# A change to a kernel

A Trainium2 kernel in Tile for eight cores. Each change is traced through the code before it is run; then its result is given, and at the end why.

## The reference

~~~python
import jax, jax.numpy as jnp
from jax import lax
import numpy as np
D_MODEL = 2048
BATCH = 1
SEQ = 512
DEPTH = 1
FOX_HEAD_DIM = 128
FOX_WIDTH = D_MODEL // 2
FOX_HEADS = FOX_WIDTH // FOX_HEAD_DIM
RWKV_HEAD_DIM = 64
RWKV_WIDTH = D_MODEL // 2
RWKV_HEADS = RWKV_WIDTH // RWKV_HEAD_DIM
DECAY_LORA = max(32, int(round(D_MODEL ** 0.5 * 1.8 / 32)) * 32)
AAA_LORA = max(32, int(round(D_MODEL ** 0.5 * 1.8 / 32)) * 32)
Q_BLOCK = 128
RMS_EPS = 1e-6
GN_EPS = 64e-5
L2_EPS = 1e-12
FOX_SIZES = (FOX_WIDTH, FOX_WIDTH, FOX_WIDTH, FOX_WIDTH, FOX_HEADS)
RWKV_SIZES = (RWKV_WIDTH, RWKV_WIDTH, RWKV_WIDTH, RWKV_WIDTH, DECAY_LORA, AAA_LORA)
FOX_COLS = sum(FOX_SIZES)
RWKV_COLS = sum(RWKV_SIZES)
IN_COLS = FOX_COLS + RWKV_COLS + 2 * D_MODEL
kernel_name = "fox_rwkv7_gated_parallel_hybrid"
def _split(u, sizes):
    idx = [int(i) for i in np.cumsum(sizes)[:-1]]
    return jnp.split(u, idx, axis=-1)
def _rmsnorm(x, g):
    xf = x.astype(jnp.float32)
    y = xf * lax.rsqrt(jnp.mean(xf * xf, axis=-1, keepdims=True) + RMS_EPS)
    return (y * g.astype(jnp.float32)).astype(x.dtype)
def _token_shift(u, mu):
    prev = jnp.pad(u, ((0, 0), (1, 0), (0, 0)))[:, :-1]
    return u + (prev - u) * mu
def _fox_attention(q, k, v, log_f):
    c = jnp.cumsum(log_f, axis=-1)
    T = q.shape[2]
    scale = FOX_HEAD_DIM ** -0.5
    outs = []
    for i in range(T // Q_BLOCK):
        s0, e = i * Q_BLOCK, (i + 1) * Q_BLOCK
        qb, kb, vb = q[:, :, s0:e], k[:, :, :e], v[:, :, :e]
        logits = (jnp.einsum('bhqd,bhkd->bhqk', qb, kb) * scale
                  + c[:, :, s0:e, None] - c[:, :, None, :e])
        causal = jnp.arange(e)[None, :] <= jnp.arange(s0, e)[:, None]
        logits = jnp.where(causal, logits, -jnp.inf)
        p = jax.nn.softmax(logits, axis=-1)
        outs.append(jnp.einsum('bhqk,bhkd->bhqd', p, vb))
    return jnp.concatenate(outs, axis=2)
def _rwkv7_scan(r, decay, k, v, kk, b):
    B, T, H, N = r.shape
    S0 = jnp.zeros((B, H, N, N), jnp.float32)
    xs = tuple(jnp.moveaxis(t, 1, 0) for t in (r, decay, k, v, kk, b))
    def step(S, inp):
        r_t, w_t, k_t, v_t, kk_t, b_t = inp
        sa = jnp.einsum('bhvk,bhk->bhv', S, -kk_t)
        S = (S * w_t[:, :, None, :] + sa[..., None] * b_t[:, :, None, :]
             + v_t[..., None] * k_t[:, :, None, :])
        y = jnp.einsum('bhvk,bhk->bhv', S, r_t)
        return S, y
    _, ys = lax.scan(step, S0, xs)
    return jnp.moveaxis(ys, 0, 1)
def _hybrid_layer(x, norm_gain, w_in, fox_forget_bias, rwkv_shift_mix, rwkv_w0, rwkv_w2,
                  rwkv_a0, rwkv_a2, rwkv_k_k, rwkv_k_a, rwkv_r_k, rwkv_ln_w, rwkv_ln_b,
                  w_proj_fox, w_proj_rwkv, w_out):
    B, T, _ = x.shape
    f32 = jnp.float32
    h = _rmsnorm(x, norm_gain)
    u = h @ w_in
    u_fox, u_rwkv, g_a, g_b = _split(u, (FOX_COLS, RWKV_COLS, D_MODEL, D_MODEL))
    q, k, v, z_a, f_logit = _split(u_fox.astype(f32), FOX_SIZES)
    to_heads = lambda t: t.reshape(B, T, FOX_HEADS, FOX_HEAD_DIM).transpose(0, 2, 1, 3)
    log_f = jax.nn.log_sigmoid(f_logit + fox_forget_bias.astype(f32)).transpose(0, 2, 1)
    o_a = _fox_attention(to_heads(q), to_heads(k), to_heads(v), log_f)
    o_a = o_a.transpose(0, 2, 1, 3).reshape(B, T, FOX_WIDTH) * jax.nn.silu(z_a)
    u_rwkv = _token_shift(u_rwkv.astype(f32), rwkv_shift_mix.astype(f32))
    r, kr, vr, z_b, w_down, a_down = _split(u_rwkv, RWKV_SIZES)
    w = -jax.nn.softplus(-(rwkv_w0.astype(f32) + jnp.tanh(w_down) @ rwkv_w2.astype(f32))) - 0.5
    decay = jnp.exp(-jnp.exp(w))
    a = jax.nn.sigmoid(rwkv_a0.astype(f32) + a_down @ rwkv_a2.astype(f32))
    heads = lambda t: t.reshape(B, T, RWKV_HEADS, RWKV_HEAD_DIM)
    kk = heads(kr * rwkv_k_k.astype(f32))
    kk = kk / jnp.maximum(jnp.sqrt(jnp.sum(kk * kk, axis=-1, keepdims=True)), L2_EPS)
    kr = kr * (1.0 + (a - 1.0) * rwkv_k_a.astype(f32))
    rh, kh, vh, ah = heads(r), heads(kr), heads(vr), heads(a)
    y = _rwkv7_scan(rh, heads(decay), kh, vh, kk, kk * ah)
    mu = jnp.mean(y, axis=-1, keepdims=True)
    var = jnp.mean(jnp.square(y - mu), axis=-1, keepdims=True)
    y = ((y - mu) * lax.rsqrt(var + GN_EPS)).reshape(B, T, RWKV_WIDTH)
    y = y * rwkv_ln_w.astype(f32) + rwkv_ln_b.astype(f32)
    bonus = jnp.sum(rh * kh * rwkv_r_k.astype(f32), axis=-1, keepdims=True) * vh
    o_b = (y + bonus.reshape(B, T, RWKV_WIDTH)) * jax.nn.silu(z_b)
    o_a = o_a.astype(x.dtype) @ w_proj_fox
    o_b = o_b.astype(x.dtype) @ w_proj_rwkv
    m = jax.nn.sigmoid(g_a) * o_a + jax.nn.sigmoid(g_b) * o_b
    return x + m @ w_out
def setup_float32(seed: int = 0) -> dict:
    key = jax.random.key(0)
    ks = jax.random.split(key, 20)
    n = jax.random.normal
    L, D = DEPTH, D_MODEL
    return {
        "x": n(ks[0], (BATCH, SEQ, D), jnp.float32),
        "norm_gain": 1.0 + 0.05 * n(ks[1], (L, D), jnp.float32),
        "w_in": n(ks[2], (L, D, IN_COLS), jnp.float32) * D ** -0.5,
        "fox_forget_bias": 3.0 + 0.5 * n(ks[3], (L, FOX_HEADS), jnp.float32),
        "rwkv_shift_mix": jax.random.uniform(ks[4], (L, RWKV_COLS), jnp.float32),
        "rwkv_w0": jax.random.uniform(ks[5], (L, RWKV_WIDTH), jnp.float32, -6.5, -1.5),
        "rwkv_w2": n(ks[6], (L, DECAY_LORA, RWKV_WIDTH), jnp.float32) * 0.5 * DECAY_LORA ** -0.5,
        "rwkv_a0": 0.1 * n(ks[7], (L, RWKV_WIDTH), jnp.float32),
        "rwkv_a2": n(ks[8], (L, AAA_LORA, RWKV_WIDTH), jnp.float32) * AAA_LORA ** -0.5,
        "rwkv_k_k": 0.85 + 0.05 * n(ks[9], (L, RWKV_WIDTH), jnp.float32),
        "rwkv_k_a": 1.0 + 0.05 * n(ks[10], (L, RWKV_WIDTH), jnp.float32),
        "rwkv_r_k": -0.04 + 0.02 * n(ks[11], (L, RWKV_HEADS, RWKV_HEAD_DIM), jnp.float32),
        "rwkv_ln_w": 1.0 + 0.05 * n(ks[12], (L, RWKV_WIDTH), jnp.float32),
        "rwkv_ln_b": 0.02 * n(ks[13], (L, RWKV_WIDTH), jnp.float32),
        "w_proj_fox": n(ks[14], (L, FOX_WIDTH, D), jnp.float32) * FOX_WIDTH ** -0.5,
        "w_proj_rwkv": n(ks[15], (L, RWKV_WIDTH, D), jnp.float32) * RWKV_WIDTH ** -0.5,
        "w_out": n(ks[16], (L, D, D), jnp.float32) * D ** -0.5,
        "final_norm_gain": 1.0 + 0.05 * n(ks[17], (D,), jnp.float32),
    }
def reference_float32(x, norm_gain, w_in, fox_forget_bias, rwkv_shift_mix, rwkv_w0, rwkv_w2,
              rwkv_a0, rwkv_a2, rwkv_k_k, rwkv_k_a, rwkv_r_k, rwkv_ln_w, rwkv_ln_b,
              w_proj_fox, w_proj_rwkv, w_out, final_norm_gain):
    h = x
    for l in range(DEPTH):
        h = _hybrid_layer(h, norm_gain[l], w_in[l], fox_forget_bias[l], rwkv_shift_mix[l],
                          rwkv_w0[l], rwkv_w2[l], rwkv_a0[l], rwkv_a2[l], rwkv_k_k[l],
                          rwkv_k_a[l], rwkv_r_k[l], rwkv_ln_w[l], rwkv_ln_b[l],
                          w_proj_fox[l], w_proj_rwkv[l], w_out[l])
    return _rmsnorm(h, final_norm_gain)
_drawn_inputs = setup_float32
def setup_float32(seed=0):
    import zlib
    import numpy as np
    out = dict(_drawn_inputs(seed))
    spreads = {}
    factors = {'rwkv_w2': 8.0,
     'rwkv_a0': 6.271,
     'rwkv_k_k': 4.531,
     'rwkv_k_a': 4.337,
     'rwkv_r_k': 4.888,
     'rwkv_ln_w': 4.73,
     'rwkv_ln_b': 8.0}
    for name, (base, spread) in spreads.items():
        noise = np.random.default_rng([zlib.crc32(name.encode()), seed]).standard_normal(out[name].shape)
        drawn = base * np.exp(spread * noise) if base else spread * noise
        out[name] = __import__('jax').numpy.asarray(drawn.astype(out[name].dtype))
    for name, factor in factors.items():
        out[name] = (out[name] * factor).astype(out[name].dtype)
    return out
def setup_inputs():
    return {k: jnp.asarray(v).astype(jnp.bfloat16) for k, v in setup_float32(0).items()}
def reference(**inputs):
    out = reference_float32(**{k: v.astype(jnp.float32) for k, v in inputs.items()})
    return jax.tree.map(lambda v: v.astype(jnp.bfloat16), out)
~~~

## The kernel

This version passes the check below. Parts that the changes do not touch are left out, as marked.

~~~python
import math
from concourse import mybir
import concourse.bass as bass
BF = mybir.dt.bfloat16
F32 = mybir.dt.float32
ACT = mybir.ActivationFunctionType
ALU = mybir.AluOpType
AX = mybir.AxisListType
C8 = ("core_a", "core_b", "hbm")
GROUPS = [list(range(8))]
P = 128
T = 512
D = 2048
FOXW = 1024
RB = 4104
GA = 4104 + 4288
GB = GA + 2048
CDEC = math.exp(-0.5)
SHARE = {'cbn': 'ls', 'qT': 'Em', 'kT': 'rnh', 'fth': 'kk', 'fzs': 'shk', 'yT': 'kkr', 'dW': 'kkr', 'ysq': 'sq', 'yz': 'b', 'y2': 'av', 'thz': 'thw', 'rk': 'fa', 'bv': 'tha', 'zw': 'shwd', 'bz': 'shad', 'm0': 'sq', 'm1': 'b', 'm2': 'av', 'm3': 'kkr', 'nPQ': 'sg', 'yo0': 'w_ga', 'yo1': 'w_gb', 'KX': 'xn', 'xs': 'xh', 'RhT': 'LT0', 'S': 'LT1', 'w_o': 'w_kr', 'w_pfr': 'w_vz'}
def input_shard_spec():
    v = (None, C8)
    return {
        "fox_forget_bias": v,
        "rwkv_w0": v, "rwkv_a0": v, "rwkv_k_k": v, "rwkv_k_a": v,
        "rwkv_ln_w": v, "rwkv_ln_b": v,
        "rwkv_r_k": (None, C8, None),
        "rwkv_w2": (None, None, C8), "rwkv_a2": (None, None, C8),
        "w_proj_fox": (None, None, C8), "w_proj_rwkv": (None, None, C8),
        "w_out": (None, None, C8),
        "final_norm_gain": (C8,),
    }
def kernel(tc, ins, outs):
    nc = tc.nc
    V = nc.vector
# ... lines 35 to 38 left out
    with tc.sbuf_pool(name="const", bufs=1) as cp, tc.sbuf_pool(name="act", bufs=1) as ap, tc.sbuf_pool(name="tmp", bufs=2) as tp, \
            tc.psum_pool(name="pu", bufs=2) as pu, tc.psum_pool(name="pw", bufs=4) as pw, \
            tc.psum_pool(name="ph", bufs=1) as ph:
        def at(shape, dt, name):
            return ap.tile(list(shape), dt, name=name, tag=SHARE.get(name, name))
        def psu(shape=(P, 512), dt=F32):
            return pu.tile(list(shape), dt, name="u", tag="u")
        def psw(shape=(P, 512), dt=F32):
            return pw.tile(list(shape), dt, name="w", tag="w")
        dep = mybir.DependencyInfo(mybir.DependencyClass.Sync, mybir.DependencyReason.DATA)
        prg = cp.tile([16, P], BF, name="prg")
        nc.sync.dma_start(out=prg[:], in_=ins["norm_gain"][0].rearrange("(k p) -> k p", p=P))
        xh = at([P, 1024], BF, "xh")
        for hf in range(2):
            nc.sync.dma_start(out=xh[64 * hf:64 * hf + 64, :], in_=x[bass.ds(spid * 64, 64), 1024 * hf:1024 * hf + 1024])
        hT = at([P, 4, 4, 8, 64], BF, "hT")
        lor = at([96, 2, T], BF, "lor")
        oa_all = at([P, 8, T], BF, "oa_all")
        ob_all = [at([P, 8, 256], BF, f"ob_all{j}") for j in range(2)]
        w_fvf = at([P, 16, 154], BF, "w_fvf")
        w_fq = at([P, 16, P], BF, "w_fq")
        w_fk = at([P, 16, P], BF, "w_fk")
        w_fz = at([P, 16, P], BF, "w_fz")
        mall = [w[:].rearrange("p a b -> p (a b)")[:, 0:2048].rearrange("p (r f) -> p r f", r=8) for w in (w_fq, w_fk, w_fz, w_fvf)]
        rcvs = [at([P, 8, 260], BF, f"rcv{t}")[:] for t in range(4)]
        shared = [hT[:], lor[:], oa_all[:], ob_all[0][:], ob_all[1][:]] + mall + rcvs
        cm = tc.collective(replica_groups=GROUPS, shared_outs=shared, sems=16)
        cc = cm.__enter__()
        nsem = [0]
        def send(dst, src, pat="R p f -> S p R f"):
            i = nsem[0]
            nsem[0] += 1
            inc = cc.remote_dma_broadcast_einops(dst, src, remote_sem=cc.sems[i], repeat=pat)
            cc.wait_inc(cc.sems[i], inc, acquire=[dst])
        chain = []
        def queued(inst, lag=2):
            if len(chain) >= lag:
                tc.add_manual_dep(inst.ins, chain[-lag].ins.name, dep, reason="bounded load queue")
            chain.append(inst)
        def wcols(t, col, n, dyn=None, pieces=1, free=False):
            for j in range(pieces):
                kk = 16 // pieces
                rows = win[j * kk * P:(j + 1) * kk * P]
                src = rows[:, bass.ds(spid * (n if dyn is None else dyn) + col, n)]
                with nc.allow_non_contiguous_dma(reason="narrow column slices"):
                    d_ = nc.sync.dma_start(out=t[:, j * kk:(j + 1) * kk, :], in_=src.rearrange("(k p) c -> p k c", p=P))
                    if not free:
                        queued(d_)
        wkr = at([P, 2, 16, P], BF, "w_kr")
        wvz = at([P, 2, 16, P], BF, "w_vz")
        w_k, w_r, w_v, w_zb = wkr[:, 0], wkr[:, 1], wvz[:, 0], wvz[:, 1]
        w_ga = at([P, 16, 256], BF, "w_ga")
        w_gb = at([P, 16, 256], BF, "w_gb")
        wcols(w_fvf[:, :, 0:P], 2048, P, free=True)
        wcols(w_fvf[:, :, 129:141], RB + 4096, 12, free=True)
        wcols(w_fvf[:, :, 141:153], RB + 4192, 12, free=True)
        wcols(w_fvf[:, :, P:P + 1], 4096, 1, free=True)
        prm = cp.tile([16, P], BF, name="prm")
        V.memset(prm[:], 0.0)
        mu = ins["rwkv_shift_mix"]
        w2 = at([96, P], BF, "w2")
        a2 = at([96, P], BF, "a2")
        fb = cp.tile([P, 1], BF, name="fb")
        fgb = cp.tile([P, 256], BF, name="fgb")
# ... lines 103 to 113 left out
        ident = cp.tile([P, P], BF, name="ident")
# ... lines 115 to 117 left out
        mhalf = cp.tile([P, 8], F32, name="mhalf")
        V.memset(mhalf[:], -0.5)
        warm = tp.tile([P, 8], F32, name="warm")
        nc.scalar.activation(warm[:], mhalf[:], ACT.Square)
        pairm = cp.tile([P, P], F32, name="pairm")
        V.memset(pairm[:], 0.0)
        for i0 in range(2):
            for j0 in range(2):
                nc.vector.tensor_copy(pairm[64 * i0:64 * i0 + 64, 64 * j0:64 * j0 + 64], ident[64 * i0:64 * i0 + 64, 64 * i0:64 * i0 + 64])
        def sel(t, pattern, op, base, cm, fill=0.0):
            nc.gpsimd.affine_select(out=t, in_=t, pattern=pattern, compare_op=op, fill=fill, base=base,
                                    channel_multiplier=cm)
        pgs = psw((P, 16), BF)
        nc.tensor.transpose(pgs[:], prg[:], ident[0:16, 0:16])
        gc = cp.tile([P, 16], F32, name="gc")
        nc.vector.tensor_copy(gc[:], pgs[:])
        xn = at([P, 1024], BF, "xn")
        ss = tp.tile([P, 1], F32, name="ss")
        nc.scalar.activation(xn[:], xh[:], ACT.Square, accum_out=ss[:])
        pss0 = psw((P, 1))
        nc.tensor.matmul(pss0[:], lhsT=pairm[:], rhs=ss[:], start=True, stop=True)
        ms = tp.tile([P, 1], F32, name="ms")
        nc.vector.tensor_scalar(out=ms[:], in0=pss0[:], scalar1=1.0 / D, scalar2=1e-6, op0=ALU.mult, op1=ALU.add)
        rs = tp.tile([P, 1], F32, name="rs")
        nc.gpsimd.tensor_tensor(out=rs[:], in0=ms[:], in1=mhalf[:, 0:1], op=ALU.pow)
        nc.vector.tensor_scalar(out=xn[:], in0=xh[:], scalar1=rs[:], scalar2=None, op0=ALU.mult)
        hs = at([P, 4, 2, 2, 64], BF, "hs")
        for g in range(4):
            pt = psw((P, 2, P), BF)
            for j in range(2):
                nc.tensor.transpose(pt[:, j, :], xn[:, (2 * g + j) * P:(2 * g + j + 1) * P], ident[:])
# ... lines 149 to 152 left out
            else:
                for j in range(2):
                    kb = 2 * g + j
                    for hf in range(2):
                        nc.scalar.activation(hs[:, g, j, hf], pt[:, j, 64 * hf:64 * hf + 64], ACT.Copy,
                                             scale=gc[:, kb + 8 * hf:kb + 8 * hf + 1])
            send(hT[:, g], hs[:, g].rearrange("p a b t -> p (a b) t"), "R p k t -> S p k R t")
        KORD = [(g, j, hf) for g in range(4) for j in range(2) for hf in range(2)]
        def kidx(q):
            return 2 * q[0] + q[1] + 8 * q[2]
        def hrhs(q):
            return hT[:, q[0], 2 * q[1] + q[2]].rearrange("p r t -> p (r t)")
        def ones(shape, name, v=1.0, dt=BF):
            t = cp.tile(list(shape), dt, name=name)
            V.memset(t[:], v)
            return t
# ... lines 169 to 171 left out
        LEV = [2, 4, 8, 16, 32]
# ... lines 173 to 179 left out
        m_ui = cp.tile([P, P], BF, name="m_ui")
        V.tensor_copy(m_ui[:], bd[:])
        sel(m_ui[:], [[1, P]], ALU.is_ge, 0, -1)
        m_su = cp.tile([P, P], BF, name="m_su")
# ... lines 184 to 195 left out
        bd64 = cp.tile([P, P], BF, name="bd64")
        V.tensor_scalar(out=bd64[:], in0=bd[:], scalar1=1.0 / 64, scalar2=None, op0=ALU.mult)
        cmat = cp.tile([P, P], BF, name="cmat")
        V.tensor_sub(cmat[:], ident[:], bd64[:])
        m_nsu = cp.tile([P, P], BF, name="m_nsu")
        V.tensor_scalar(out=m_nsu[:], in0=m_su[:], scalar1=-1.0, scalar2=None, op0=ALU.mult)
        rst = ones([P, 8, 64], "rst", 1.0)
        V.memset(rst[:, :, 0:1], 0.0)
        i2 = cp.tile([P, 64], BF, name="i2")
# ... lines 205 to 208 left out
        for s in LEV:
            nb = 64 // s
            idh = ident[:].rearrange("p (n two s) -> p n two s", two=2, s=s)
            mxd[s] = cp.tile([P, nb, s], BF, name=f"mxd{s}")
            V.tensor_tensor(out=mxd[s][:], in0=mx[s][:].unsqueeze(2).to_broadcast([P, nb, s]), in1=idh[:, :, 0, :], op=ALU.max)
            for h in range(2):
                t = cp.tile([P, 512], BF, name=f"xz{s}_{h}")
# ... lines 216 to 218 left out
        m2ti = cp.tile([P, P], BF, name="m2ti")
        V.tensor_add(m2ti[:], m2t[:].rearrange("p a b -> p (a b)"), ident[:])
        gtbd = ones([P, 8, P], "gtbd", 0.0)
        E = at([P, 8, 65], BF, "E")
        V.memset(E[:, :, 0:1], 1.0)
        eps6 = ones([P, 1], "eps6", 1e-6, F32)
        nc.scalar.copy(wkr[0:1, 0, 0, 0:1], hs[0:1, 3, 0, 1, 0:1])
        wcols(w_k, RB + 1024, P, pieces=2)
        wcols(w_r, RB, P, pieces=2)
        wcols(w_v, RB + 2048, P, pieces=2)
        wcols(w_zb, RB + 3072, P, pieces=2)
        wcols(w_fq, 0, P, pieces=2)
        wcols(w_fk, 1024, P, pieces=2)
        wcols(w_fz, 3072, P, pieces=2)
        wcols(w_ga, GA, 256, pieces=2)
        wcols(w_gb, GB, 256, pieces=2)
        w_pfr = at([P, 2, 8, 256], BF, "w_pfr")
        w_pf, w_pr = w_pfr[:, 0], w_pfr[:, 1]
        queued(nc.sync.dma_start(out=w_pf, in_=ins["w_proj_fox"][0].rearrange("(k p) c -> p k c", p=P)))
        queued(nc.sync.dma_start(out=w_pr, in_=ins["w_proj_rwkv"][0].rearrange("(k p) c -> p k c", p=P)))
        w_o = at([P, 16, 256], BF, "w_o")
        queued(nc.sync.dma_start(out=w_o[:], in_=ins["w_out"][0].rearrange("(k p) c -> p k c", p=P)))
        ld_(out=fgb[:], in_=ins["final_norm_gain"][:].partition_broadcast(P))
        xs = at([P, 4, 256], BF, "xs")
        queued(nc.sync.dma_start(out=xs[:], in_=x[:, bass.ds(spid * 256, 256)].rearrange("(t p) c -> p t c", p=P)))
        def proj(w, m=P, c0=0, mid=None, at_=9):
            ps = psu()
            for i, q in enumerate(KORD):
                if i == at_ and mid is not None:
                    mid()
                nc.tensor.matmul(ps[0:m, :], lhsT=w[:, kidx(q), c0:c0 + m], rhs=hrhs(q), start=(i == 0), stop=(i == 15))
            return ps
        def shifted(ps, j, name, m=P, dt=BF):
            t1 = tp.tile([P, 520], BF, name="t1", bufs=3)
            V.memset(t1[:, 0:1], 0.0)
            nc.scalar.activation(t1[0:m, 1:513], ps[0:m, :], ACT.Identity, scale=pc[0:m, 23 + j:24 + j])
            o = at([P, T], dt, "sh" + name)
            nc.vector.scalar_tensor_tensor(out=o[0:m, :], in0=ps[0:m, :], scalar=omu[0:m, j:j + 1],
                                           in1=t1[0:m, 0:512], op0=ALU.mult, op1=ALU.add)
            return o
        def bt(name, dt=BF, shape=(P, T)):
            return at(shape, dt, name)
# ... lines 261 to 284 left out
        pc = cp.tile([P, 32], F32, name="pc")
        nc.vector.tensor_copy(pc[:, 16:32], pps[:])
        w0h = cp.tile([P, 2], F32, name="w0h")
        nc.vector.tensor_scalar(out=w0h[:], in0=pc[:, 16:18], scalar1=0.5, scalar2=None, op0=ALU.mult)
        kah = cp.tile([P, 2], F32, name="kah")
        nc.vector.tensor_scalar(out=kah[:, 0:1], in0=pc[:, 19:20], scalar1=0.5, scalar2=None, op0=ALU.mult)
        nc.vector.tensor_scalar(out=kah[:, 1:2], in0=pc[:, 19:20], scalar1=-0.5, scalar2=1.0, op0=ALU.mult, op1=ALU.add)
        omu = cp.tile([P, 6], F32, name="omu")
        nc.vector.tensor_scalar(out=omu[:], in0=pc[:, 23:29], scalar1=-1.0, scalar2=1.0, op0=ALU.mult, op1=ALU.add)
        rkbd = cp.tile([P, P], BF, name="rkbd")
# ... lines 295 to 303 left out
        V.scalar_tensor_tensor(out=lf[:], in0=fl[:], scalar=0.0, in1=fln[:], op0=ALU.min, op1=ALU.subtract)
        lfs = [bt(f"lfs{j}", BF, shape=(P, 4)) for j in range(3)]
        rem = bt("rem", F32, shape=(P, 4))
        V.tensor_scalar(out=rem[:], in0=lf[:], scalar1=-1.0, scalar2=None, op0=ALU.mult)
# ... lines 308 to 314 left out
        V.tensor_scalar(out=kkr[:], in0=ks[:], scalar1=pc[:, 18:19], scalar2=None, op0=ALU.mult)
# ... lines 316 to 322 left out
        V.tensor_scalar(out=ssm[:], in0=pss[:], scalar1=1e-24, scalar2=None, op0=ALU.max)
# ... lines 324 to 339 left out
        V.tensor_scalar(out=ld, in0=sg[:], scalar1=-CDEC / 2, scalar2=-CDEC / 2, op0=ALU.mult, op1=ALU.add)
# ... lines 341 to 347 left out
        for bk in range(4):
            for j in range(3):
                nc.tensor.matmul(pc_b[:, bk, :], lhsT=lfs[j][:, bk:bk + 1].to_broadcast([P, P]), rhs=ut[:, 0, :],
                                 start=(j == 0), stop=(j == 2))
        pof = psw((P, 4))
        for j in range(3):
            nc.tensor.matmul(pof[:], lhsT=ut[:, 1, :], rhs=lfs[j][:], start=(j == 0), stop=(j == 2))
        off = bt("off", F32, shape=(P, 4))
        V.tensor_tensor_scan(off[:], ut[:, 1, 0:4], pof[:], 0.0, ALU.mult, ALU.add)
        cbn = bt("cbn", F32, shape=(P, 4, P))
        nc.scalar.activation(cbn[:, 0, :], pc_b[:, 0, :], ACT.Copy)
        for bk in range(1, 4):
            nc.scalar.activation(cbn[:, bk, :], pc_b[:, bk, :], ACT.Identity, bias=off[:, bk - 1:bk])
        rnh = bt("rnh", BF, shape=(P, 4, 2, 64))
        V.tensor_copy(rnh[:], rnf[:].unsqueeze(3).to_broadcast([P, 4, 2, 64]))
        rn = psw((P, 4, P))
        def rn_mm():
            for p in range(4):
                nc.tensor.matmul(rn[:, p, :], lhsT=rnh[:, p].rearrange("p h k -> p (h k)"), rhs=ident[:], start=True, stop=True)
# ... lines 367 to 370 left out
        av = bt("av")
        V.tensor_scalar(out=av[:], in0=tha[:], scalar1=0.5, scalar2=0.5, op0=ALU.mult, op1=ALU.add)
        fa = bt("fa")
        V.tensor_scalar(out=fa[:], in0=tha[:], scalar1=kah[:, 0:1], scalar2=kah[:, 1:2], op0=ALU.mult, op1=ALU.add)
        kp = bt("kp")
        nc.gpsimd.tensor_mul(kp[:], ks[:], fa[:])
        b = bt("b")
        V.tensor_mul(b[:], kk[:], av[:])
        def c8(t):
            return t[:].rearrange("p (a b) -> p a b", b=64)
        WC = E[:, :, 64:65].to_broadcast([P, 8, 64])
        kt = bt("kt")
        V.tensor_tensor(out=c8(kt), in0=c8(kk), in1=E[:, :, 0:64], op=ALU.mult)
# ... lines 384 to 392 left out
        V.tensor_tensor(out=c8(rt), in0=c8(rr), in1=E[:, :, 1:65], op=ALU.mult)
        def gram(l, r, h, alloc=psw):
            ps = alloc((P, 4, P))
            for p in range(4):
                nc.tensor.matmul(ps[:, p, :], lhsT=l[64 * h:64 * h + 64, p * P:(p + 1) * P],
                                 rhs=r[64 * h:64 * h + 64, p * P:(p + 1) * P], start=True, stop=True)
            return ps
        def mb(m):
            return m.unsqueeze(1).to_broadcast([P, 4, P])
        idb = mb(ident[:])
        LT, Dm, DT = [], [], []
        GB1 = at([P, 4, 4, P], BF, "GB1")
        GB2 = at([P, 4, 4, P], BF, "GB2")
        pg = {}
        def first_grams():
            for h in range(2):
                pg[h, 0] = gram(btl, kt, h)
                pg[h, 1] = gram(kt, btl, h)
        ps_fq = proj(w_fq, mid=first_grams, at_=11)
        msched.__exit__(None, None, None)
        qT = bt("qT")
        nc.scalar.activation(qT[:], ps_fq[:], ACT.Copy, scale=P ** -0.5)
        for h in range(2):
            ps = pg[h, 0]
            lt = bt(f"LT{h}", shape=(P, 4, P))
            V.tensor_tensor(out=lt[:], in0=ps[:], in1=mb(m_nsu[:]), op=ALU.mult)
            V.tensor_tensor(out=lt[:], in0=lt[:], in1=idb, op=ALU.add)
            LT.append(lt)
            dt_ = GB2[:, 2 + h]
            V.tensor_tensor(out=dt_, in0=lt[:], in1=mb(m2ti[:]), op=ALU.mult)
            ps = pg[h, 1]
            d = GB2[:, h]
            V.tensor_tensor(out=d, in0=ps[:], in1=mb(m2[:].rearrange("p a b -> p (a b)")), op=ALU.mult)
            V.tensor_tensor(out=d, in0=d, in1=idb, op=ALU.add)
            Dm.append(d)
            DT.append(dt_)
        KX = bt("KX", shape=(P, 4, 2, P))
        Vt = bt("Vt", shape=(P, 4, P))
# ... lines 431 to 434 left out
        def pss_(shape=(P, 512), dt=F32):
            sidx[0] += 1
            return ph.tile(list(shape), dt, name="side", tag=f"hg{sidx[0] % 2}")
        def ttr(src):
            ps = pss_((P, 4, P), BF)
            for p in range(4):
                nc.tensor.transpose(ps[:, p, :], src[:, p * P:(p + 1) * P], ident[:])
            return ps
        def side_t(src, dst, eng):
            ps = ttr(src)
            if dst is KX:
                nc.scalar.activation(KX[:, :, :, 0:64], ps[:].rearrange("q a (h k) -> q a h k", h=2), ACT.Copy)
            elif eng == "v":
                V.tensor_copy(dst[:], ps[:])
            else:
                nc.scalar.activation(dst[:], ps[:], ACT.Copy)
        def side_g(dct, l, r, m, t, h):
            ps = gram(l, r, h, pss_)
            nc.scalar.activation(t, ps[:], ACT.Copy)
            nc.gpsimd.tensor_tensor(out=t, in0=t, in1=mb(m[:]), op=ALU.mult)
            dct[h] = t
        def side_kv():
            ps = pss_((P, 4, 2, 64))
            for p in range(4):
                for h in range(2):
                    nc.tensor.matmul(ps[:, p, h, :], lhsT=BmT[h][:, p, :], rhs=Vt[:, p, 64 * h:64 * h + 64], start=True, stop=True)
            nc.scalar.activation(KX[:, :, :, 64:128], ps[:], ACT.Copy)
        sides = {
            2: [lambda h=h: side_g(BmT, ktl, kt, m_su, GB1[:, 2 * h], h) for h in range(2)] + [lambda: side_t(vr, Vt, "v")],
# ... lines 464 to 468 left out
        for s in LEV:
            nb = 64 // s
            def half(t, j, p=None):
                if p is None:
                    return t.rearrange("q (n two s) -> q n two s", two=2, s=s)[:, :, j, :]
                return t[:, p * P:(p + 1) * P].rearrange("q (n two s) -> q n two s", two=2, s=s)[:, :, j, :]
            pd = {}
            for h in range(2):
                fD = Dm[h].rearrange("q a b -> q (a b)")
                X = xz[s, h]
                ps = psw((P, 4, nb, s))
                for p in range(4):
                    nc.tensor.matmul(ps[:, p], lhsT=LT[h][:, p, :], rhs=half(fD, 0, p), start=True, stop=True)
                V.tensor_tensor(out=X[:].rearrange("q (a n two s) -> q a n two s", a=4, two=2, s=s)[:, :, :, 0, :], in0=ps[:],
                                in1=mxd[s][:].unsqueeze(1).to_broadcast([P, 4, nb, s]), op=ALU.mult)
            for h in range(2):
                fD = Dm[h].rearrange("q a b -> q (a b)")
                fDT = DT[h].rearrange("q a b -> q (a b)")
                X = xz[s, h]
                pd = psw((P, 2, 4, nb, s))
                if s != LEV[-1]:
                    ps = pd[:, 0]
                    for p in range(4):
                        nc.tensor.matmul(ps[:, p], lhsT=DT[h][:, p, :], rhs=half(X[:], 0, p), start=True, stop=True)
                    nc.scalar.activation(half(fD, 0), ps.rearrange("q a n s -> q (a n) s"), ACT.Copy)
                ps = pd[:, 1]
                for p in range(4):
                    nc.tensor.matmul(ps[:, p], lhsT=X[:, p * P:(p + 1) * P], rhs=half(fDT, 1, p), start=True, stop=True)
                if h == 0:
                    nc.scalar.activation(half(fDT, 1), ps.rearrange("q a n s -> q (a n) s"), ACT.Copy)
                else:
                    V.tensor_copy(half(fDT, 1), ps.rearrange("q a n s -> q (a n) s"))
# ... lines 501 to 503 left out
        ps = proj(w_fk)
        nc.scalar.activation(kT[:], ps[:], ACT.Copy)
        PT = bt("PT", shape=(P, 4, 4, P))
        prs = {}
        def logits(i):
            n = (i + 1) * P
            ps = psu()
            nc.tensor.matmul(ps[:, 0:n], lhsT=qT[:, i * P:n], rhs=kT[:, 0:n], start=True, stop=False, skip_group_check=True)
            nc.tensor.matmul(ps[:, i * P:n], lhsT=ident[:], rhs=cneg[:], start=False, stop=True, skip_group_check=True)
            lg = tp.tile([P, T], F32, name="lg", bufs=4)
            V.tensor_add(lg[:, 0:n], ps[:, 0:n], cbn[:].rearrange("p a b -> p (a b)")[:, 0:n])
            nm = tp.tile([P, 1], F32, name="nm", bufs=4)
            V.tensor_reduce(out=nm[:], in_=lg[:, 0:n], axis=AX.X, op=ALU.max, negate=True)
            pr = tp.tile([P, T], BF, name="pr", bufs=4)
            sm = tp.tile([P, 1], F32, name="sm", bufs=4)
            nc.scalar.activation(pr[:, 0:n], lg[:, 0:n], ACT.Exp, bias=nm[:], accum_out=sm[:])
            rcp = tp.tile([P, 1], F32, name="rcp", bufs=4)
            V.reciprocal(rcp[:], sm[:])
            V.tensor_scalar(out=pr[:, 0:n], in0=pr[:, 0:n], scalar1=rcp[:], scalar2=None, op0=ALU.mult)
            prs[i] = pr
        def ptrans(i):
            pst = psu((P, 4, P), BF)
            for k in range(i + 1):
                nc.tensor.transpose(pst[:, k, :], prs[i][:, k * P:(k + 1) * P], ident[:])
            nc.scalar.activation(PT[:, i, 0:i + 1, :], pst[:, 0:i + 1, :], ACT.Copy)
        sga = []
        def gate(w, lst, n, j):
            ps = proj(w, P, j * P)
            t = bt(f"{n}{j}")
            nc.scalar.activation(t[:], ps[:], ACT.Tanh, scale=0.5)
            lst.append(t)
        logits(0)
        logits(1)
        zs = shifted(proj(w_zb), 3, "z")
        thz = bt("thz")
        nc.scalar.activation(thz[:], zs[:], ACT.Tanh, scale=0.5)
        zb = bt("zb")
        V.tensor_scalar(out=thz[:], in0=thz[:], scalar1=0.5, scalar2=0.5, op0=ALU.mult, op1=ALU.add)
        V.tensor_mul(zb[:], thz[:], zs[:])
        rk = bt("rk")
        nc.gpsimd.tensor_mul(rk[:], rr[:], kp[:])
        psb = psu()
        nc.tensor.matmul(psb[:], lhsT=rkbd, rhs=rk[:], start=True, stop=True)
        bv = bt("bv")
        V.tensor_mul(bv[:], psb[:], vr[:])
        bz = bt("bz")
        V.scalar_tensor_tensor(out=bz[:], in0=bv[:], scalar=pc[:, 22:23], in1=zb[:], op0=ALU.add, op1=ALU.mult)
        zw = bt("zw")
        V.tensor_scalar(out=zw[:], in0=zb[:], scalar1=pc[:, 21:22], scalar2=None, op0=ALU.mult)
        logits(2)
        logits(3)
        ps = proj(w_fz)
        fth = bt("fth")
        nc.scalar.activation(fth[:], ps[:], ACT.Tanh, scale=0.5)
        fzs = bt("fzs")
        V.scalar_tensor_tensor(out=fzs[:], in0=fth[:], scalar=1.0, in1=ps[:], op0=ALU.add, op1=ALU.mult)
        gate(w_ga, sga, "ga", 0)
        hp2 = tc.high_priority(400)
        hp2.__enter__()
        nPQ = bt("nPQ", shape=(P, 4, 2, P))
        for h in range(2):
            ps = psw((P, 4, P))
            for p in range(4):
                nc.tensor.matmul(ps[:, p, :], lhsT=DT[h][:, p, :], rhs=KX[:, p, h, :], start=True, stop=True)
            if h == 0:
                nc.scalar.activation(nPQ[:, :, h, :], ps[:], ACT.Copy, scale=-1.0)
            else:
                V.tensor_scalar(out=nPQ[:, :, h, :], in0=ps[:], scalar1=-1.0, scalar2=None, op0=ALU.mult)
        dW = bt("dW", shape=(P, 8, 64))
        nc.gpsimd.tensor_tensor(out=dW[:], in0=i2[:].unsqueeze(1).to_broadcast([P, 8, 64]), in1=WC, op=ALU.mult)
        hg = [ph.tile([P, 512], F32, name=f"hg{e}", tag=f"hg{e}") for e in range(2)]
        for e in range(2):
            rw = slice(64 * e, 64 * e + 64)
            for h in range(2):
                po = slice(64 * h, 64 * h + 64)
# ... lines 579 to 588 left out
            for h in range(2):
                po = slice(64 * h, 64 * h + 64)
                V.tensor_tensor(out=g4[po, :, po], in0=hg[e][po, 0:256].rearrange("q (a k) -> q a k", k=64),
                                in1=d4[po], op=ALU.add)
        ps = psw((P, 4, P))
        for h in range(2):
            for p in range(4):
                nc.tensor.matmul(ps[64 * h:64 * h + 64, p, :], lhsT=nPQ[:, p, h, 0:64], rhs=AbT[h][:, p, :],
                                 start=True, stop=True)
        RhT = bt("RhT")
        V.tensor_tensor(out=RhT[:], in0=ps[:].rearrange("q a b -> q (a b)"), in1=rt[:], op=ALU.add)
        Y = [psw((P, 512)) for h in range(2)]
        for h in range(2):
# ... lines 602 to 612 left out
        def groupnorm(hf):
            tk = slice(256 * hf, 256 * hf + 256)
            V.tensor_copy(yT[0:64, tk], Y[0][0:64, tk])
            nc.scalar.activation(yT[64:128, tk], Y[1][64:128, tk], ACT.Copy)
            pyc = psw((P, 256))
            nc.tensor.matmul(pyc[:], lhsT=cmat[:], rhs=yT[:, tk], start=True, stop=True)
            nc.scalar.activation(ysq[:, tk], pyc[:], ACT.Square)
            V.tensor_mul(yz[:, tk], pyc[:], zw[:, tk])
            pvar = psw((P, 2, 2))
            for b_ in range(2):
                nc.tensor.matmul(pvar[:, b_, :], lhsT=ysq[:, 256 * hf + 128 * b_:256 * hf + 128 * b_ + 128], rhs=bd64[:, 0:P:64],
                                 start=True, stop=True)
            ve = bt(f"ve{hf}", F32, (P, 4))
            V.tensor_scalar(out=ve[:], in0=pvar[:].rearrange("p a b -> p (a b)"), scalar1=64e-5, scalar2=None, op0=ALU.add)
            rsd = bt(f"rsd{hf}", F32, (P, 2, 2))
            nc.gpsimd.tensor_tensor(out=rsd[:].rearrange("p a b -> p (a b)"), in0=ve[:], in1=mhalf[:, 0:4], op=ALU.pow)
            rsb = bt(f"rsb{hf}", BF, (P, 2, 2, 64))
            V.tensor_copy(rsb[:], rsd[:].unsqueeze(3).to_broadcast([P, 2, 2, 64]))
            rnb = psw((P, 2, P))
            for b_ in range(2):
                nc.tensor.matmul(rnb[:, b_, :], lhsT=rsb[:, b_].rearrange("p h k -> p (h k)"), rhs=ident[:], start=True, stop=True)
            V.tensor_mul(y2[:, tk], rnb[:].rearrange("p a b -> p (a b)"), yz[:, tk])
            V.tensor_add(obT[:, hf], y2[:, tk], bz[:, tk])
            send(ob_all[hf][:], obT[:, hf])
        S = bt("S", shape=(P, 8, 64))
        for c in range(8):
            p, e = c // 2, c % 2
            o = hg[e][:, 256 + p * 64:256 + (p + 1) * 64]
            if c > 0:
                for h in range(2):
                    po = slice(64 * h, 64 * h + 64)
                    nc.tensor.matmul(Y[h][po, c * 64:(c + 1) * 64], lhsT=S[po, c, :], rhs=RhT[po, c * 64:(c + 1) * 64],
                                     start=False, stop=(c == 7), skip_group_check=True)
                if c < 7:
                    nc.tensor.matmul(o, lhsT=gtbd[:, c, :], rhs=S[:, c, :], start=False, stop=True, skip_group_check=True)
            if c < 7:
                V.tensor_copy(S[:, c + 1, :], o)
            if c in (3, 7):
                groupnorm(c // 4)
        hp2.__exit__(None, None, None)
        for i in range(4):
            ptrans(i)
        gate(w_ga, sga, "ga", 1)
        po_ = psu()
        for k in range(4):
            nc.tensor.matmul(po_[:, k * P:T], lhsT=vx[:, k, :], rhs=PT[:, k:4, k, :], start=(k == 0), stop=(k == 3),
                             skip_group_check=True)
        oaT = bt("oaT")
        V.scalar_tensor_tensor(out=oaT[:], in0=po_[:], scalar=0.5, in1=fzs[:], op0=ALU.mult, op1=ALU.mult)
        send(oa_all[:], oaT[:])
        sgb = [bt(f"gb{j}") for j in range(2)]
        def gate_quarter(t):
            ps = psu((P, 2, P))
            for j in range(2):
                for i, q in enumerate(KORD):
                    rhs = hT[:, q[0], 2 * q[1] + q[2], 2 * t:2 * t + 2, :].rearrange("p r t -> p (r t)")
                    nc.tensor.matmul(ps[:, j, :], lhsT=w_gb[:, kidx(q), j * P:(j + 1) * P], rhs=rhs, start=(i == 0), stop=(i == 15))
            for j in range(2):
                nc.scalar.activation(sgb[j][:, t * P:t * P + P], ps[:, j, :], ACT.Tanh, scale=0.5)
        def merge_quarter(t):
            tk = slice(t * P, t * P + P)
            lt = slice((t % 2) * P, (t % 2) * P + P)
            m = bt(f"m{t}", shape=(P, 2, P))
            ps = psw((P, 2, 2, P))
            for j in range(2):
                for k in range(8):
                    nc.tensor.matmul(ps[:, j, 0, :], lhsT=w_pf[:, k, j * P:(j + 1) * P], rhs=oa_all[:, k, tk], start=(k == 0), stop=(k == 7))
            for j in range(2):
                for k in range(8):
                    nc.tensor.matmul(ps[:, j, 1, :], lhsT=w_pr[:, k, j * P:(j + 1) * P], rhs=ob_all[t // 2][:, k, lt], start=(k == 0),
                                     stop=(k == 7))
            for j in range(2):
                t1 = tp.tile([P, P], BF, name="mt1")
                V.scalar_tensor_tensor(out=t1[:], in0=sga[j][:, tk], scalar=1.0, in1=ps[:, j, 0, :], op0=ALU.add, op1=ALU.mult)
                t2 = tp.tile([P, P], BF, name="mt2")
                V.scalar_tensor_tensor(out=t2[:], in0=sgb[j][:, tk], scalar=1.0, in1=ps[:, j, 1, :], op0=ALU.add, op1=ALU.mult)
                V.tensor_add(m[:, j, :], t1[:], t2[:])
            send(mall[t], m[:].rearrange("p a b -> p (a b)"))
        yos = {}
        def out_tile(t):
            ps = psu((P, 256))
            for c in range(8):
                for j in range(2):
                    nc.tensor.matmul(ps[:], lhsT=mall[t][:, c, j * P:j * P + P], rhs=w_o[:, 2 * c + j, :],
                                     start=(j == 0 and c == 0), stop=(j == 1 and c == 7))
            tt = tp.tile([P, 256], F32, name="tt")
            V.scalar_tensor_tensor(out=tt[:], in0=ps[:], scalar=0.5, in1=xs[:, t, :], op0=ALU.mult, op1=ALU.add)
            snd = at([P, 260], BF, f"snd{t}")
            jk = tp.tile([P, 256], BF, name="jk")
            V.memset(snd[:, 258:260], 0.0)
            sq1 = tp.tile([P, 1], F32, name="sq1")
            nc.scalar.activation(jk[:], tt[:], ACT.Square, accum_out=sq1[:])
            V.tensor_mul(snd[:, 0:256], tt[:], fgb[:])
            V.tensor_copy(snd[:, 256:257], sq1[:])
            V.tensor_sub(snd[:, 257:258], sq1[:], snd[:, 256:257])
            send(rcvs[t], snd[:])
        def finish(t):
            rcv = rcvs[t]
            s2 = tp.tile([P, 1], F32, name="s2")
            V.tensor_reduce(out=s2[:], in_=rcv[:, :, 256:258], axis=AX.XY, op=ALU.add)
            r1 = tp.tile([P, 1], F32, name="r1")
            nc.scalar.activation(r1[:], s2[:], ACT.Sqrt, scale=1.0 / D, bias=eps6[:])
            r2 = tp.tile([P, 1], F32, name="r2")
            V.reciprocal(r2[:], r1[:])
            if t % 2 == 0:
                yos[t // 2] = at([P, 2, 8, 256], BF, f"yo{t // 2}")
            yo = yos[t // 2][:, t % 2]
            V.tensor_scalar(out=yo, in0=rcv[:, :, 0:256], scalar1=r2[:], scalar2=None, op0=ALU.mult)
            nc.sync.dma_start(out=out[t * P:(t + 1) * P, :], in_=yo.rearrange("p a b -> p (a b)"))
        gate_quarter(0)
        gate_quarter(1)
        ms2 = tc.manual_schedule(engines={mybir.EngineType.PE, mybir.EngineType.DVE, mybir.EngineType.Activation})
        ms2.__enter__()
        merge_quarter(0)
        merge_quarter(1)
        gate_quarter(2)
        out_tile(0)
        merge_quarter(2)
        gate_quarter(3)
        merge_quarter(3)
        nc.scalar.activation(warm[:, 0:1], sgb[1][:, 511:512], ACT.Sqrt, scale=0.0, bias=eps6[:])
        finish(0)
        out_tile(1)
        out_tile(2)
        out_tile(3)
        finish(1)
        finish(2)
        finish(3)
        ms2.__exit__(None, None, None)
        cm.__exit__(None, None, None)
~~~

## The check

Each version is built for the chip and then run in the instruction-level simulator with its race detector on. The run must end, and the outputs must be finite and agree with the reference within bounds. A version can fail by a data race, a semaphore race, a deadlock, NaN or inf, wrong values, a read of memory that it has not written, or a refusal by the build. The simulator fills memory that was never written with NaN and refuses most reads of bytes that still belong to an earlier tile. Tile gives a tile its slot at its first write; tiles of one tag take their slots in the order in which the code first writes them, while other ready work may be reordered; a deadlock over slots is found when the kernel is built. The race detector takes semaphore waits and drains, with what follows from them, as order. Queue order serves between TensorE's matmuls and transposes, except in the row-tile case below; on another engine it does not order a compute instruction's write after an earlier compute instruction's read, whatever the distance. It also counts as data races, when nothing orders them, two engines on one PSUM bank and 32-partition quadrant, reads included; two matmuls from different row tiles of one tiling mode into one bank and quadrant; and two Pool instructions in which different Q7 cores both read or both write the same 16 partitions, the cores being counted from each operand's start partition. A wait on an engine's compute instruction covers its earlier compute instructions. Most reads of SBUF or PSUM bytes last written under another tensor's name are refused, padding included.

## Change 1, to the kernel above

~~~diff
--- before.py
+++ after.py
@@ -60,9 +60,9 @@
         w_fk = at([P, 16, P], BF, "w_fk")
         w_fz = at([P, 16, P], BF, "w_fz")
         mall = [w[:].rearrange("p a b -> p (a b)")[:, 0:2048].rearrange("p (r f) -> p r f", r=8) for w in (w_fq, w_fk, w_fz, w_fvf)]
-        rcvs = [at([P, 8, 260], BF, f"rcv{t}")[:] for t in range(4)]
+        rcvs = [at([P, 8, 129], F32, f"rcv{t}")[:] for t in range(4)]
         shared = [hT[:], lor[:], oa_all[:], ob_all[0][:], ob_all[1][:]] + mall + rcvs
-        cm = tc.collective(replica_groups=GROUPS, shared_outs=shared, sems=16)
+        cm = tc.collective(replica_groups=GROUPS, shared_outs=shared, sems=18)
         cc = cm.__enter__()
         nsem = [0]
         def send(dst, src, pat="R p f -> S p R f"):
@@ -526,12 +526,11 @@
             for k in range(i + 1):
                 nc.tensor.transpose(pst[:, k, :], prs[i][:, k * P:(k + 1) * P], ident[:])
             nc.scalar.activation(PT[:, i, 0:i + 1, :], pst[:, 0:i + 1, :], ACT.Copy)
-        sga = []
-        def gate(w, lst, n, j):
+        sga = bt("sga", shape=(P, 2, T))
+        sgb = bt("sgb", shape=(P, 2, T))
+        def gate(w, dst, j):
             ps = proj(w, P, j * P)
-            t = bt(f"{n}{j}")
-            nc.scalar.activation(t[:], ps[:], ACT.Tanh, scale=0.5)
-            lst.append(t)
+            nc.scalar.activation(dst[:, j], ps[:], ACT.Tanh, scale=0.5)
         logits(0)
         logits(1)
         zs = shifted(proj(w_zb), 3, "z")
@@ -557,7 +556,7 @@
         nc.scalar.activation(fth[:], ps[:], ACT.Tanh, scale=0.5)
         fzs = bt("fzs")
         V.scalar_tensor_tensor(out=fzs[:], in0=fth[:], scalar=1.0, in1=ps[:], op0=ALU.add, op1=ALU.mult)
-        gate(w_ga, sga, "ga", 0)
+        gate(w_ga, sga, 0)
         hp2 = tc.high_priority(400)
         hp2.__enter__()
         nPQ = bt("nPQ", shape=(P, 4, 2, P))
@@ -652,7 +651,7 @@
         hp2.__exit__(None, None, None)
         for i in range(4):
             ptrans(i)
-        gate(w_ga, sga, "ga", 1)
+        gate(w_ga, sga, 1)
         po_ = psu()
         for k in range(4):
             nc.tensor.matmul(po_[:, k * P:T], lhsT=vx[:, k, :], rhs=PT[:, k:4, k, :], start=(k == 0), stop=(k == 3),
@@ -660,56 +659,52 @@
         oaT = bt("oaT")
         V.scalar_tensor_tensor(out=oaT[:], in0=po_[:], scalar=0.5, in1=fzs[:], op0=ALU.mult, op1=ALU.mult)
         send(oa_all[:], oaT[:])
-        sgb = [bt(f"gb{j}") for j in range(2)]
         def gate_quarter(t):
             ps = psu((P, 2, P))
             for j in range(2):
                 for i, q in enumerate(KORD):
                     rhs = hT[:, q[0], 2 * q[1] + q[2], 2 * t:2 * t + 2, :].rearrange("p r t -> p (r t)")
                     nc.tensor.matmul(ps[:, j, :], lhsT=w_gb[:, kidx(q), j * P:(j + 1) * P], rhs=rhs, start=(i == 0), stop=(i == 15))
-            for j in range(2):
-                nc.scalar.activation(sgb[j][:, t * P:t * P + P], ps[:, j, :], ACT.Tanh, scale=0.5)
-        def merge_quarter(t):
+            nc.scalar.activation(sgb[:, :, t * P:t * P + P], ps[:], ACT.Tanh, scale=0.5)
+        def merge_quarter(t, parts):
             tk = slice(t * P, t * P + P)
             lt = slice((t % 2) * P, (t % 2) * P + P)
             m = bt(f"m{t}", shape=(P, 2, P))
-            ps = psw((P, 2, 2, P))
-            for j in range(2):
-                for k in range(8):
-                    nc.tensor.matmul(ps[:, j, 0, :], lhsT=w_pf[:, k, j * P:(j + 1) * P], rhs=oa_all[:, k, tk], start=(k == 0), stop=(k == 7))
-            for j in range(2):
-                for k in range(8):
-                    nc.tensor.matmul(ps[:, j, 1, :], lhsT=w_pr[:, k, j * P:(j + 1) * P], rhs=ob_all[t // 2][:, k, lt], start=(k == 0),
-                                     stop=(k == 7))
-            for j in range(2):
-                t1 = tp.tile([P, P], BF, name="mt1")
-                V.scalar_tensor_tensor(out=t1[:], in0=sga[j][:, tk], scalar=1.0, in1=ps[:, j, 0, :], op0=ALU.add, op1=ALU.mult)
-                t2 = tp.tile([P, P], BF, name="mt2")
-                V.scalar_tensor_tensor(out=t2[:], in0=sgb[j][:, tk], scalar=1.0, in1=ps[:, j, 1, :], op0=ALU.add, op1=ALU.mult)
-                V.tensor_add(m[:, j, :], t1[:], t2[:])
-            send(mall[t], m[:].rearrange("p a b -> p (a b)"))
+            for js in parts:
+                j0, nj = js[0], len(js)
+                pf = psw((P, nj, P))
+                for j in js:
+                    for k in range(8):
+                        nc.tensor.matmul(pf[:, j - j0, :], lhsT=w_pf[:, k, j * P:(j + 1) * P], rhs=oa_all[:, k, tk], start=(k == 0), stop=(k == 7))
+                t1 = tp.tile([P, 2, P], BF, name="mt1")
+                V.scalar_tensor_tensor(out=t1[:, 0:nj], in0=sga[:, j0:j0 + nj, tk], scalar=1.0, in1=pf[:], op0=ALU.add, op1=ALU.mult)
+                pr_ = psw((P, nj, P))
+                for j in js:
+                    for k in range(8):
+                        nc.tensor.matmul(pr_[:, j - j0, :], lhsT=w_pr[:, k, j * P:(j + 1) * P], rhs=ob_all[t // 2][:, k, lt], start=(k == 0),
+                                         stop=(k == 7))
+                t2 = tp.tile([P, 2, P], BF, name="mt2")
+                V.scalar_tensor_tensor(out=t2[:, 0:nj], in0=sgb[:, j0:j0 + nj, tk], scalar=1.0, in1=pr_[:], op0=ALU.add, op1=ALU.mult)
+                V.tensor_add(m[:, j0:j0 + nj, :], t1[:, 0:nj], t2[:, 0:nj])
+                send(mall[t][:, :, j0 * P:(j0 + nj) * P], m[:, j0:j0 + nj, :].rearrange("p a b -> p (a b)"))
         yos = {}
         def out_tile(t):
             ps = psu((P, 256))
-            for c in range(8):
-                for j in range(2):
+            for j in range(2):
+                for c in range(8):
                     nc.tensor.matmul(ps[:], lhsT=mall[t][:, c, j * P:j * P + P], rhs=w_o[:, 2 * c + j, :],
                                      start=(j == 0 and c == 0), stop=(j == 1 and c == 7))
             tt = tp.tile([P, 256], F32, name="tt")
             V.scalar_tensor_tensor(out=tt[:], in0=ps[:], scalar=0.5, in1=xs[:, t, :], op0=ALU.mult, op1=ALU.add)
-            snd = at([P, 260], BF, f"snd{t}")
+            snd = at([P, 129], F32, f"snd{t}")
             jk = tp.tile([P, 256], BF, name="jk")
-            V.memset(snd[:, 258:260], 0.0)
-            sq1 = tp.tile([P, 1], F32, name="sq1")
-            nc.scalar.activation(jk[:], tt[:], ACT.Square, accum_out=sq1[:])
-            V.tensor_mul(snd[:, 0:256], tt[:], fgb[:])
-            V.tensor_copy(snd[:, 256:257], sq1[:])
-            V.tensor_sub(snd[:, 257:258], sq1[:], snd[:, 256:257])
+            nc.scalar.activation(jk[:], tt[:], ACT.Square, accum_out=snd[:, 128:129])
+            V.tensor_mul(snd[:, 0:128].bitcast(BF), tt[:], fgb[:])
             send(rcvs[t], snd[:])
         def finish(t):
             rcv = rcvs[t]
             s2 = tp.tile([P, 1], F32, name="s2")
-            V.tensor_reduce(out=s2[:], in_=rcv[:, :, 256:258], axis=AX.XY, op=ALU.add)
+            V.tensor_reduce(out=s2[:], in_=rcv[:, :, 128:129], axis=AX.XY, op=ALU.add)
             r1 = tp.tile([P, 1], F32, name="r1")
             nc.scalar.activation(r1[:], s2[:], ACT.Sqrt, scale=1.0 / D, bias=eps6[:])
             r2 = tp.tile([P, 1], F32, name="r2")
@@ -717,25 +712,26 @@
             if t % 2 == 0:
                 yos[t // 2] = at([P, 2, 8, 256], BF, f"yo{t // 2}")
             yo = yos[t // 2][:, t % 2]
-            V.tensor_scalar(out=yo, in0=rcv[:, :, 0:256], scalar1=r2[:], scalar2=None, op0=ALU.mult)
+            V.tensor_scalar(out=yo[:, 0:5], in0=rcv[:, 0:5, 0:128].bitcast(BF), scalar1=r2[:], scalar2=None, op0=ALU.mult)
+            nc.scalar.activation(yo[:, 5:8], rcv[:, 5:8, 0:128].bitcast(BF), ACT.Copy, scale=r2[:])
             nc.sync.dma_start(out=out[t * P:(t + 1) * P, :], in_=yo.rearrange("p a b -> p (a b)"))
         gate_quarter(0)
         gate_quarter(1)
         ms2 = tc.manual_schedule(engines={mybir.EngineType.PE, mybir.EngineType.DVE, mybir.EngineType.Activation})
         ms2.__enter__()
-        merge_quarter(0)
-        merge_quarter(1)
+        merge_quarter(0, [(0, 1)])
+        merge_quarter(1, [(0, 1)])
         gate_quarter(2)
         out_tile(0)
-        merge_quarter(2)
+        merge_quarter(2, [(0, 1)])
         gate_quarter(3)
-        merge_quarter(3)
-        nc.scalar.activation(warm[:, 0:1], sgb[1][:, 511:512], ACT.Sqrt, scale=0.0, bias=eps6[:])
+        nc.scalar.activation(warm[:, 0:1], sgb[:, 1, 511:512], ACT.Sqrt, scale=0.0, bias=eps6[:])
         finish(0)
         out_tile(1)
+        merge_quarter(3, [(0,), (1,)])
+        finish(1)
         out_tile(2)
         out_tile(3)
-        finish(1)
         finish(2)
         finish(3)
         ms2.__exit__(None, None, None)
~~~

### Trace

1. The hunks in order.
 - `rcvs[t]` goes from BF `[P, 8, 260]` (4160 B) to F32 `[P, 8, 129]` (4128 B). `sems` goes from 16 to 18.
 - `sga` and `sgb` become two tiles `[P, 2, T]` in BF, in place of `ga0`, `ga1`, `gb0`, `gb1`. `gate` writes `dst[:, j]`.
 - `gate_quarter` does one Tanh over `[P, 2, P]`.
 - `merge_quarter(t, parts)` takes two "w" PSUM tiles (`pf`, `pr_`) per part, doubles `mt1` and `mt2` to `[P, 2, P]`, and sends a column range of `mall[t]`.
 - `out_tile` swaps the c and j loops. `snd` is F32 `[P, 129]`, with BF data through `bitcast` and the square sum in column 128.
 - `finish` reads column 128 and splits the final scaling between DVE (blocks 0-4) and ScalarE (blocks 5-7).
 - The tail order changes: warm, `finish(0)`, `out_tile(1)`, merge 3 in two parts, `finish(1)`, then the rest.

2. Semaphores. Each `send` takes `cc.sems[i]` and raises `nsem`. Printed sends in the passing code: 4 for `hT`, 2 for `ob_all`, 1 for `oa_all`, 4 for `mall`, 4 for `rcvs`, which is 15. `lor` is in `shared` with no printed send, so one in the left-out lines makes 16, the old constant. After the change only merge 3 sends twice, so 17 are used at indices 0 to 16. 18 covers that and index 17 stays idle. No semaphore serves two sends.

3. Space. `sga` is 2·512·2 = 2048 B and replaces two of 1024 B; `sgb` likewise. Each `rcv` shrinks by 32 B. `mt1` and `mt2` grow by 256 B in each of two slots, 1024 B in all. `sq1` goes. Growth is about 1 KiB at most, too small to form a sum over. Neither `sga` nor `sgb` is a key or value in `SHARE`, so each has its own tag and takes over nobody's bytes.

4. Who writes `sga` and `sgb` before merge? `gate(w_ga, sga, 0)` writes `sga[:, 0]` and `gate(w_ga, sga, 1)` writes `sga[:, 1]`, both over all 512 columns. `gate_quarter(t)` writes `sgb[:, :, t*P:t*P+P]`. Merge 0 and 1 follow quarters 0 and 1; merge 2 follows quarter 2; merge 3 follows quarter 3. The warm activation reads `sgb[:, 1, 511:512]`, written by quarter 3 just before it. With `scale=0.0` the value is finite, so the result is sqrt(1e-6). Closed.

5. PSUM in merge. For `[(0, 1)]`: j0 = 0, nj = 2, `pf` is 2·128·4 = 1024 B, one bank slot. The j = 0 group runs k = 0 to 7 to its end, then j = 1 starts. Could that start spoil j = 0? The Trainium skill's PSUM page says that a starting matmul clears bits over the bank and not data, so the finished j = 0 columns stay. For `(1,)`: j0 = 1, nj = 1, `pf[:, 0]` with `lhsT=w_pf[:, k, 128:256]`. The target index `j - j0` is 0. Good.

6. Bank collision: does DVE read `pf` while PE writes `pr_`? They are two tiles of tag "w" in four slots, each padded to a bank. In merge 3 four are taken: pf, pr_, pf, pr_. The fifth user waits for a release, and every reader is a DVE instruction earlier in the code. `Y` was released by `groupnorm`. The manual order of PE and DVE gives each consumer after its producer, so no slot cycle arises.

7. Operands of the DVE line: in0 is `sga[:, j0:j0+nj, tk]` in SBUF `[P, nj, 128]`, in1 is `pf[:]` in PSUM `[P, nj, 128]`, out is `t1[:, 0:nj]`. There is one PSUM tensor input. For nj = 1 the upper half of `t1` is neither written nor read, since `t1[:, 0:nj]` is all the add takes. Closed.

8. The split send. dst is `mall[3][:, :, 0:128]`, then `mall[3][:, :, 128:256]`; src is `[P, 128]` each. Pattern `R p f -> S p R f` gives `[P, 8, 128]`. The two destinations are disjoint, each with its own semaphore and `acquire=[dst]`. Is a destination written in pieces acceptable? The hT sends already put `S p k R t` with R inside k, so each sender writes runs at a stride. `out_tile(3)` reads 0:128 in its j = 0 loop and 128:256 for j = 1, both after their own acquires. Earlier readers of `w_fvf` are early projections, on the same tile that `mall[3]` views.

9. `out_tile` accumulation: start at j = 0, c = 0; a middle trip is j = 1, c = 0 with neither flag; stop at j = 1, c = 7. That is 16 products, and `w_o[:, 2*c+j]` still matches `mall[:, c, j*P:]`. The sum is the same up to order.

10. `snd`. `V.tensor_mul(snd[:, 0:128].bitcast(BF), ...)` gives 256 BF columns against `tt` and `fgb` at 256, covering bytes 0-511. `accum_out=snd[:, 128:129]` fills bytes 512-515. The writes from ScalarE and DVE are disjoint and every byte of the 516 is written before the send. Could a finite check see NaN in the packed words? The top half of each F32 is a finite BF value whose exponent is not all ones, so the word is finite. Source and destination are both F32, so there is no cast.

11. The old pad. `V.memset(snd[:, 258:260], 0.0)` brought 516 B to 520 B. Does the remote DMA need 8-byte rows? Now receiver block r starts at 516·r, a multiple of 4, aligned for F32, and 258·r is a whole BF index for the bitcast. The Trainium skill's DMA page names 512 B as the size below which a read-modify-write costs time, and gives no 8-byte rule for a plain copy. The builder's own rule is not visible, so a small risk stays.

12. `finish`. `rcv[:, :, 128:129]` is `[P, 8, 1]`, reduced over XY to `[P, 1]`: eight F32 partial sums. The old high and low BF pieces summed to the same thing, slightly less exactly. `rcv[:, 0:5, 0:128].bitcast(BF)` has inner step 1 and outer step 129 words, or 258 BF; shape `[P, 5, 256]` matches `yo[:, 0:5]`. ScalarE gets `[P, 3, 256]` with `scale=r2[:]`, a `[P, 1]` F32 pointer, as `gc` serves elsewhere. The two engines write disjoint parts of `yo` and only share reads. The output DMA reads both parts, and Tile tracks both writers.

13. Tail order across cores. `finish(0)` waits for every core's `out_tile(0)`, which precedes it everywhere. `out_tile(1)` needs merge 1, earlier. Merge 3 needs `oa_all` and `ob_all[1]`, sent long before. `finish(1)` needs `out_tile(1)`, earlier. `out_tile(3)` needs both parts of merge 3. Every edge points back in the one program, so no cycle of cores. `yo0` takes `w_ga` after gate 1; `yo1` takes `w_gb` after quarter 3; `m3` takes `kkr` after `yT` as before. After the warm Sqrt only Square, Copy and Sqrt run on ScalarE.

14. Weighing. No step leaves a race, missing write, wrong index or cycle. The riskiest new access is the BF view of the F32 receive block with a 516-byte pitch; it closes on `rcvs = [at([P, 8, 129], F32, f"rcv{t}")[:] ...]` together with `snd` of the same 129 words and both parts written. What remains is builder support for the strided bitcast and the unpadded row. The forecast is a pass.

Verdict before the run: it passes the check (chance of passing: 82 in 100).

### Result

The version passed the check.

## Why change 1 passed

A near version produced NaN or inf:

~~~text
concourse.bass_interp.WorkerFailure: Worker process crashed during simulation: 1 (exit code 1), 2 (exit code 1), 4 (exit code 1)
Worker 1 raised bass_rust.NonfiniteError: snd0_1532 has 2 nan elements, 0.006009615384615385%
(The other workers' errors are in this exception's `raised`, and on stderr.)
~~~

From that version to this one:

~~~diff
--- before.py
+++ after.py
@@ -61,5 +61,5 @@
         w_fz = at([P, 16, P], BF, "w_fz")
         mall = [w[:].rearrange("p a b -> p (a b)")[:, 0:2048].rearrange("p (r f) -> p r f", r=8) for w in (w_fq, w_fk, w_fz, w_fvf)]
-        rcvs = [at([P, 8, 260], BF, f"rcv{t}")[:] for t in range(4)]
+        rcvs = [at([P, 8, 129], F32, f"rcv{t}")[:] for t in range(4)]
         shared = [hT[:], lor[:], oa_all[:], ob_all[0][:], ob_all[1][:]] + mall + rcvs
         cm = tc.collective(replica_groups=GROUPS, shared_outs=shared, sems=18)
@@ -697,14 +697,13 @@
             tt = tp.tile([P, 256], F32, name="tt")
             V.scalar_tensor_tensor(out=tt[:], in0=ps[:], scalar=0.5, in1=xs[:, t, :], op0=ALU.mult, op1=ALU.add)
-            snd = at([P, 260], BF, f"snd{t}")
+            snd = at([P, 129], F32, f"snd{t}")
             jk = tp.tile([P, 256], BF, name="jk")
-            V.memset(snd[:, 258:260], 0.0)
-            nc.scalar.activation(jk[:], tt[:], ACT.Square, accum_out=snd[:, 256:258].bitcast(F32))
-            V.tensor_mul(snd[:, 0:256], tt[:], fgb[:])
+            nc.scalar.activation(jk[:], tt[:], ACT.Square, accum_out=snd[:, 128:129])
+            V.tensor_mul(snd[:, 0:128].bitcast(BF), tt[:], fgb[:])
             send(rcvs[t], snd[:])
         def finish(t):
             rcv = rcvs[t]
             s2 = tp.tile([P, 1], F32, name="s2")
-            V.tensor_reduce(out=s2[:], in_=rcv[:, :, 256:258].bitcast(F32), axis=AX.XY, op=ALU.add)
+            V.tensor_reduce(out=s2[:], in_=rcv[:, :, 128:129], axis=AX.XY, op=ALU.add)
             r1 = tp.tile([P, 1], F32, name="r1")
             nc.scalar.activation(r1[:], s2[:], ACT.Sqrt, scale=1.0 / D, bias=eps6[:])
@@ -714,6 +713,6 @@
                 yos[t // 2] = at([P, 2, 8, 256], BF, f"yo{t // 2}")
             yo = yos[t // 2][:, t % 2]
-            V.tensor_scalar(out=yo[:, 0:5], in0=rcv[:, 0:5, 0:256], scalar1=r2[:], scalar2=None, op0=ALU.mult)
-            nc.scalar.activation(yo[:, 5:8], rcv[:, 5:8, 0:256], ACT.Copy, scale=r2[:])
+            V.tensor_scalar(out=yo[:, 0:5], in0=rcv[:, 0:5, 0:128].bitcast(BF), scalar1=r2[:], scalar2=None, op0=ALU.mult)
+            nc.scalar.activation(yo[:, 5:8], rcv[:, 5:8, 0:128].bitcast(BF), ACT.Copy, scale=r2[:])
             nc.sync.dma_start(out=out[t * P:(t + 1) * P, :], in_=yo.rearrange("p a b -> p (a b)"))
         gate_quarter(0)
~~~

The riskiest place is the record that packs 256 BF values and one fp32 square sum into one tile. The message names `snd0_1532` and gives 2 NaN elements and a share; the share fits a count over the whole tile in elements of its declared dtype.

In the near version that tile was `at([P, 260], BF, ...)`, and `accum_out=snd[:, 256:258].bitcast(F32)` left an fp32 number in two BF columns. The lower half is mantissa bits, in effect arbitrary; where the eight bits in the BF exponent position are all ones and the rest is not zero, it reads as NaN. That happens for roughly one row in 256. Two elements in 128 · 260 = 33280 are 0.0060096 %, the printed share. The message does not name their column, but the rest is excluded: columns 0-255 hold the same products that give finite outputs in the passing version, column 257 is the upper half of a finite sum, and columns 258-259 are set to zero. That leaves column 256.

`snd = at([P, 129], F32, f"snd{t}")` turns this round. The sum is a true fp32 in column 128, and `V.tensor_mul(snd[:, 0:128].bitcast(BF), ...)` puts two finite BF values in each word. The upper one supplies the fp32 exponent, which is then never all ones, so every word is finite whatever the lower one holds. `finish` reads the received copy as fp32 only in column 128 and through BF views in columns 0-127, so those reads are finite too. The two writers fill 512 and 4 of the 516 bytes, so no unwritten pad is sent.

The trace in hindsight. The forecast was right. Step 10 decided it: it asked whether the finite check could see NaN in the packed words and closed that on the exponent of the upper half. It did not say that the opposite packing fails, which the near run shows. Step 2 rests partly on left-out lines: 15 sends are printed and the sixteenth, for `lor`, is inferred; the count of 17 after the change fits `sems=18`. The early readers of `w_fvf` that step 8 names are not among the printed lines. The result settles the doubts of steps 11 and 14 for the build and the simulator: the 516-byte row and the strided `bitcast` are accepted. What the chip does with them was not run.

To carry over. When a change packs fp32 and bf16 data into one tile, check for each read which bits the dtype of its view takes as an exponent: bf16 pairs read as fp32 stay finite if the upper ones are, while fp32 bits read as bf16 can be NaN in the lower half.
